# Synchronisation of the double-buffered key-normalisation scratch on the vector engine, inside the projection stage that also prepares the RWKV streams

A Trainium2 kernel in raw Bass, reviewed for correctness before it was run.

## The reference

~~~python
import jax, jax.numpy as jnp
from jax import lax
import numpy as np
D_MODEL = 1024
BATCH = 1
SEQ = 1024
DEPTH = 2
GRID_W = 64
CTX_LEN = 256
HEAD_DIM = 64
Q_BLOCK = 128
WINDOW = 128
ROPE_THETA = 10000.0
RMS_EPS = 1e-6
GN_EPS = 64e-5
N_EVEN = (DEPTH + 1) // 2
N_ODD = DEPTH // 2
A_HEADS = D_MODEL // (2 * HEAD_DIM)
A_KV_HEADS = A_HEADS // 4
B_HEADS = D_MODEL // (2 * HEAD_DIM)
B_LORA = 64
A_WIDTH = A_HEADS * HEAD_DIM
A_KV_WIDTH = A_KV_HEADS * HEAD_DIM
B_WIDTH = B_HEADS * HEAD_DIM
B_PROJ = 3 * B_WIDTH + 4 * B_LORA
EVEN_IN = A_WIDTH + 2 * A_KV_WIDTH + B_PROJ + A_WIDTH + B_WIDTH
EVEN_MIX = A_WIDTH + B_WIDTH
C_HEADS = D_MODEL // HEAD_DIM
C_KV_HEADS = C_HEADS // 4
C_WIDTH = C_HEADS * HEAD_DIM
C_KV_WIDTH = C_KV_HEADS * HEAD_DIM
ODD_IN = C_WIDTH + 2 * C_KV_WIDTH + C_WIDTH
kernel_name = 'hybrid_dit_gqa_rwkv7_swa_prefix'
def _rms(x, gain):
    xf = x.astype(jnp.float32)
    xf = xf * lax.rsqrt(jnp.mean(xf * xf, axis=-1, keepdims=True) + RMS_EPS)
    return xf.astype(x.dtype) * gain
def _heads(x, n):
    return x.reshape(x.shape[:-1] + (n, HEAD_DIM))
def _axial_rope(n_tokens, dtype):
    n_rows = n_tokens // GRID_W
    t = jnp.arange(n_rows * GRID_W)
    row = (t // GRID_W).astype(jnp.float32)
    col = (t % GRID_W).astype(jnp.float32)
    axis_dim = HEAD_DIM // 2
    inv = ROPE_THETA ** (-jnp.arange(0, axis_dim, 2, dtype=jnp.float32) / axis_dim)
    ang = jnp.concatenate([row[:, None] * inv, col[:, None] * inv], axis=-1)
    return jnp.cos(ang).astype(dtype), jnp.sin(ang).astype(dtype)
def _rope(x, cos, sin):
    x1, x2 = x[..., 0::2], x[..., 1::2]
    c, s = cos[None, :, None, :], sin[None, :, None, :]
    return jnp.stack([x1 * c - x2 * s, x1 * s + x2 * c], axis=-1).reshape(x.shape)
def _dense_attention(q, k, v):
    B, T, Hq, D = q.shape
    G = k.shape[2]
    R = Hq // G
    nb = T // Q_BLOCK
    scale = HEAD_DIM ** -0.5
    qb = jnp.moveaxis(q.reshape(B, nb, Q_BLOCK, G, R, D), 1, 0)
    def block(qi):
        s = jnp.einsum('bqgrd,bsgd->bgrqs', qi, k).astype(jnp.float32) * scale
        p = jax.nn.softmax(s, axis=-1).astype(v.dtype)
        return jnp.einsum('bgrqs,bsgd->bqgrd', p, v)
    o = lax.map(block, qb)
    return jnp.moveaxis(o, 0, 1).reshape(B, T, Hq * D)
def _window_attention(q, k, v, kc, vc, sink):
    B, T, Hq, D = q.shape
    G = k.shape[2]
    R = Hq // G
    L = kc.shape[1]
    nb = T // Q_BLOCK
    band = 3 * Q_BLOCK
    scale = HEAD_DIM ** -0.5
    pad = ((0, 0), (Q_BLOCK, Q_BLOCK), (0, 0), (0, 0))
    kp, vp = jnp.pad(k, pad), jnp.pad(v, pad)
    sink_b = jnp.broadcast_to(sink.reshape(G, R, 1, 1).astype(jnp.float32), (B, G, R, Q_BLOCK, 1))
    def block(i):
        start = i * Q_BLOCK
        qi = lax.dynamic_slice_in_dim(q, start, Q_BLOCK, axis=1).reshape(B, Q_BLOCK, G, R, D)
        ki = lax.dynamic_slice_in_dim(kp, start, band, axis=1)
        vi = lax.dynamic_slice_in_dim(vp, start, band, axis=1)
        qpos = start + jnp.arange(Q_BLOCK)
        kpos = start - Q_BLOCK + jnp.arange(band)
        mask = (kpos[None, :] >= 0) & (kpos[None, :] < T) & (jnp.abs(kpos[None, :] - qpos[:, None]) <= WINDOW)
        s_loc = jnp.einsum('bqgrd,bkgd->bgrqk', qi, ki).astype(jnp.float32) * scale
        s_loc = jnp.where(mask, s_loc, -jnp.inf)
        s_ctx = jnp.einsum('bqgrd,bmgd->bgrqm', qi, kc).astype(jnp.float32) * scale
        p = jax.nn.softmax(jnp.concatenate([s_loc, s_ctx, sink_b], axis=-1), axis=-1).astype(v.dtype)
        return (jnp.einsum('bgrqk,bkgd->bqgrd', p[..., :band], vi)
                + jnp.einsum('bgrqm,bmgd->bqgrd', p[..., band:band + L], vc))
    o = lax.map(block, jnp.arange(nb))
    return jnp.moveaxis(o, 0, 1).reshape(B, T, Hq * D)
def _context_attention(q, k, v, sink):
    B, L, Hq, D = q.shape
    G = k.shape[2]
    R = Hq // G
    scale = HEAD_DIM ** -0.5
    s = jnp.einsum('blgrd,bmgd->bgrlm', q.reshape(B, L, G, R, D), k).astype(jnp.float32) * scale
    if sink is not None:
        s = jnp.concatenate([s, jnp.broadcast_to(sink.reshape(G, R, 1, 1).astype(jnp.float32), (B, G, R, L, 1))], axis=-1)
    p = jax.nn.softmax(s, axis=-1)[..., :L].astype(v.dtype)
    return jnp.einsum('bgrlm,bmgd->blgrd', p, v).reshape(B, L, Hq * D)
def _rwkv_streams(p, mu, w0, w2, a0, a2, k_k, k_a):
    B, T = p.shape[:2]
    pp = jnp.pad(p, ((0, 0), (1, 1), (0, 0)))
    p = p + mu * (0.5 * (pp[:, :-2] + pp[:, 2:]) - p)
    r, k, v, zw, za = jnp.split(p, [B_WIDTH, 2 * B_WIDTH, 3 * B_WIDTH, 3 * B_WIDTH + 2 * B_LORA], axis=-1)
    zw = zw.reshape(B, T, 2, B_LORA)
    za = za.reshape(B, T, 2, B_LORA)
    w_log = -jax.nn.softplus(-(w0[:, None, None, :] + jnp.einsum('btdr,drc->dbtc', jnp.tanh(zw), w2))) - 0.5
    decay = jnp.exp(-jnp.exp(w_log.astype(jnp.float32))).astype(p.dtype)
    a = _heads(jax.nn.sigmoid(a0[:, None, None, :] + jnp.einsum('btdr,drc->dbtc', za, a2)), B_HEADS)
    kkf = _heads(k * k_k, B_HEADS).astype(jnp.float32)
    kk = (kkf / jnp.maximum(jnp.sqrt(jnp.sum(kkf * kkf, axis=-1, keepdims=True)), 1e-12)).astype(p.dtype)
    kmod = _heads(k, B_HEADS)[None] * (1 + (a - 1) * _heads(k_a, B_HEADS))
    return _heads(r, B_HEADS), _heads(decay, B_HEADS), kk, kk[None] * a, kmod, _heads(v, B_HEADS)
def _rwkv_bidir_scan(r, decay, kk, b, kmod, v, state0):
    def time_major(x):
        return jnp.moveaxis(jnp.stack([x[0], jnp.flip(x[1], axis=1)], axis=0), 2, 0)
    def both(x):
        return jnp.broadcast_to(x[None], (2,) + x.shape)
    xs = (time_major(both(r)), time_major(decay), time_major(both(kk)),
          time_major(b), time_major(kmod), time_major(both(v)))
    def step(S, inp):
        r_t, w_t, kk_t, b_t, k_t, v_t = inp
        S = (S * w_t[..., None, :]
             - jnp.einsum('dbhvk,dbhk->dbhv', S, kk_t)[..., None] * b_t[..., None, :]
             + v_t[..., None] * k_t[..., None, :])
        return S, jnp.einsum('dbhvk,dbhk->dbhv', S, r_t)
    S, y = lax.scan(step, state0, xs)
    y = jnp.moveaxis(y, 0, 2)
    return jnp.stack([y[0], jnp.flip(y[1], axis=1)], axis=0), S
def _rwkv_readout(y, r, kmod, v, rk, gn_w, gn_b):
    yf = y.astype(jnp.float32)
    mean = jnp.mean(yf, axis=-1, keepdims=True)
    var = jnp.mean(jnp.square(yf - mean), axis=-1, keepdims=True)
    yn = ((yf - mean) * lax.rsqrt(var + GN_EPS)).astype(y.dtype) * gn_w + gn_b
    bonus = jnp.sum(r[None] * kmod * rk, axis=-1, keepdims=True) * v[None]
    o = jnp.sum(yn + bonus, axis=0)
    return o.reshape(o.shape[:2] + (B_WIDTH,))
def _even_mixer(hx, hc, cos, sin, need_ctx, w_in, w_out, qn, kn, mu, w0, w2, a0, a2, k_k, k_a, rk, gn_w, gn_b):
    cuts = np.cumsum([A_WIDTH, A_KV_WIDTH, A_KV_WIDTH, B_PROJ, A_WIDTH]).tolist()
    qx, kx, vx, bx, gax, gbx = jnp.split(hx @ w_in, cuts, axis=-1)
    qc, kc, vc, bc, gac, gbc = jnp.split(hc @ w_in, cuts, axis=-1)
    qx = _rope(_rms(_heads(qx, A_HEADS), qn), cos, sin)
    kx = _rope(_rms(_heads(kx, A_KV_HEADS), kn), cos, sin)
    kc = _rms(_heads(kc, A_KV_HEADS), kn)
    vx, vc = _heads(vx, A_KV_HEADS), _heads(vc, A_KV_HEADS)
    oa_x = _dense_attention(qx, jnp.concatenate([kx, kc], axis=1), jnp.concatenate([vx, vc], axis=1))
    gn_w, gn_b = gn_w.reshape(B_HEADS, HEAD_DIM), gn_b.reshape(B_HEADS, HEAD_DIM)
    r_c, d_c, kk_c, b_c, km_c, v_c = _rwkv_streams(bc, mu, w0, w2, a0, a2, k_k, k_a)
    r_x, d_x, kk_x, b_x, km_x, v_x = _rwkv_streams(bx, mu, w0, w2, a0, a2, k_k, k_a)
    state0 = jnp.zeros((2, hx.shape[0], B_HEADS, HEAD_DIM, HEAD_DIM), hx.dtype)
    y_c, state_c = _rwkv_bidir_scan(r_c, d_c, kk_c, b_c, km_c, v_c, state0)
    y_x, _ = _rwkv_bidir_scan(r_x, d_x, kk_x, b_x, km_x, v_x, state_c)
    ob_x = _rwkv_readout(y_x, r_x, km_x, v_x, rk, gn_w, gn_b)
    out_x = jnp.concatenate([oa_x * jax.nn.silu(gax), ob_x * jax.nn.silu(gbx)], axis=-1) @ w_out
    if not need_ctx:
        return out_x, None
    oa_c = _context_attention(_rms(_heads(qc, A_HEADS), qn), kc, vc, None)
    ob_c = _rwkv_readout(y_c, r_c, km_c, v_c, rk, gn_w, gn_b)
    out_c = jnp.concatenate([oa_c * jax.nn.silu(gac), ob_c * jax.nn.silu(gbc)], axis=-1) @ w_out
    return out_x, out_c
def _odd_mixer(hx, hc, cos, sin, need_ctx, w_in, w_out, qn, kn, sink):
    cuts = np.cumsum([C_WIDTH, C_KV_WIDTH, C_KV_WIDTH]).tolist()
    qx, kx, vx, gx = jnp.split(hx @ w_in, cuts, axis=-1)
    if need_ctx:
        qc, kc, vc, gc = jnp.split(hc @ w_in, cuts, axis=-1)
    else:
        kc, vc = jnp.split(hc @ w_in[:, C_WIDTH:C_WIDTH + 2 * C_KV_WIDTH], 2, axis=-1)
    qx = _rope(_rms(_heads(qx, C_HEADS), qn), cos, sin)
    kx = _rope(_rms(_heads(kx, C_KV_HEADS), kn), cos, sin)
    kc = _rms(_heads(kc, C_KV_HEADS), kn)
    vc = _heads(vc, C_KV_HEADS)
    ox = _window_attention(qx, kx, _heads(vx, C_KV_HEADS), kc, vc, sink)
    out_x = (ox * jax.nn.silu(gx)) @ w_out
    if not need_ctx:
        return out_x, None
    oc = _context_attention(_rms(_heads(qc, C_HEADS), qn), kc, vc, sink)
    return out_x, (oc * jax.nn.silu(gc)) @ w_out
def setup_inputs(seed: int = 0) -> dict:
    key = jax.random.key(seed)
    ks = jax.random.split(key, 27)
    f32 = jnp.float32
    D = D_MODEL
    def nrm(k, shape, s):
        return jax.random.normal(k, shape, f32) * s
    return {
        'x': nrm(ks[0], (BATCH, SEQ, D), 1.0),
        'c': nrm(ks[1], (BATCH, D), 1.0),
        'ctx': nrm(ks[2], (BATCH, CTX_LEN, D), 1.0),
        'c_ctx': nrm(ks[3], (D,), 1.0),
        'w_mod': nrm(ks[4], (DEPTH, D, 3 * D), 0.5 * D ** -0.5),
        'b_mod': nrm(ks[5], (DEPTH, 3 * D), 0.01),
        'g_pre': 1.0 + nrm(ks[6], (DEPTH, D), 0.05),
        'g_post': 1.0 + nrm(ks[7], (DEPTH, D), 0.05),
        'w_in_even': nrm(ks[8], (N_EVEN, D, EVEN_IN), D ** -0.5),
        'w_out_even': nrm(ks[9], (N_EVEN, EVEN_MIX, D), EVEN_MIX ** -0.5),
        'qn_a': 1.0 + nrm(ks[10], (N_EVEN, HEAD_DIM), 0.05),
        'kn_a': 1.0 + nrm(ks[11], (N_EVEN, HEAD_DIM), 0.05),
        'mu_b': jax.random.uniform(ks[12], (N_EVEN, B_PROJ), f32, 0.1, 0.9),
        'w0_b': nrm(ks[13], (N_EVEN, 2, B_WIDTH), 0.5),
        'w2_b': nrm(ks[14], (N_EVEN, 2, B_LORA, B_WIDTH), B_LORA ** -0.5),
        'a0_b': nrm(ks[15], (N_EVEN, 2, B_WIDTH), 0.5),
        'a2_b': nrm(ks[16], (N_EVEN, 2, B_LORA, B_WIDTH), B_LORA ** -0.5),
        'kk_b': 0.85 + nrm(ks[17], (N_EVEN, B_WIDTH), 0.05),
        'ka_b': 1.0 + nrm(ks[18], (N_EVEN, B_WIDTH), 0.05),
        'rk_b': nrm(ks[19], (N_EVEN, B_HEADS, HEAD_DIM), 0.1),
        'gn_w_b': 1.0 + nrm(ks[20], (N_EVEN, B_WIDTH), 0.05),
        'gn_b_b': nrm(ks[21], (N_EVEN, B_WIDTH), 0.01),
        'w_in_odd': nrm(ks[22], (N_ODD, D, ODD_IN), D ** -0.5),
        'w_out_odd': nrm(ks[23], (N_ODD, C_WIDTH, D), C_WIDTH ** -0.5),
        'qn_c': 1.0 + nrm(ks[24], (N_ODD, HEAD_DIM), 0.05),
        'kn_c': 1.0 + nrm(ks[25], (N_ODD, HEAD_DIM), 0.05),
        'sink_c': nrm(ks[26], (N_ODD, C_HEADS), 0.5),
    }
def reference(x, c, ctx, c_ctx, w_mod, b_mod, g_pre, g_post, w_in_even, w_out_even, qn_a, kn_a,
              mu_b, w0_b, w2_b, a0_b, a2_b, kk_b, ka_b, rk_b, gn_w_b, gn_b_b,
              w_in_odd, w_out_odd, qn_c, kn_c, sink_c):
    cos, sin = _axial_rope(x.shape[1], x.dtype)
    for l in range(DEPTH):
        need_ctx = l < DEPTH - 1
        mod_x = jax.nn.silu(c) @ w_mod[l] + b_mod[l]
        mod_c = jax.nn.silu(c_ctx) @ w_mod[l] + b_mod[l]
        sh_x, sc_x, gt_x = jnp.split(mod_x[:, None, :], 3, axis=-1)
        sh_c, sc_c, gt_c = jnp.split(mod_c, 3, axis=-1)
        hx = _rms(x, g_pre[l]) * (1 + sc_x) + sh_x
        hc = _rms(ctx, g_pre[l]) * (1 + sc_c) + sh_c
        if l % 2 == 0:
            i = l // 2
            yx, yc = _even_mixer(hx, hc, cos, sin, need_ctx, w_in_even[i], w_out_even[i], qn_a[i], kn_a[i],
                                 mu_b[i], w0_b[i], w2_b[i], a0_b[i], a2_b[i], kk_b[i], ka_b[i], rk_b[i],
                                 gn_w_b[i], gn_b_b[i])
        else:
            j = l // 2
            yx, yc = _odd_mixer(hx, hc, cos, sin, need_ctx, w_in_odd[j], w_out_odd[j], qn_c[j], kn_c[j], sink_c[j])
        x = x + gt_x * _rms(yx, g_post[l])
        if need_ctx:
            ctx = ctx + gt_c * _rms(yc, g_post[l])
    return x
_drawn_inputs = setup_inputs
def setup_inputs(seed=0):
    import zlib
    import numpy as np
    out = dict(_drawn_inputs(seed))
    spreads = {}
    factors = {'g_post': 2.842,
     'qn_a': 8.0,
     'kn_a': 8.0,
     'kk_b': 6.764,
     'ka_b': 2.721,
     'gn_w_b': 4.337,
     'gn_b_b': 8.0,
     'qn_c': 8.0,
     'kn_c': 8.0,
     'sink_c': 8.0}
    for name, (base, spread) in spreads.items():
        noise = np.random.default_rng([zlib.crc32(name.encode()), seed]).standard_normal(out[name].shape)
        drawn = base * np.exp(spread * noise) if base else spread * noise
        out[name] = __import__('jax').numpy.asarray(drawn.astype(out[name].dtype))
    for name, factor in factors.items():
        out[name] = (out[name] * factor).astype(out[name].dtype)
    return out
~~~

## The kernel before

This version failed with a data race:

~~~text
RaceCondition: Single-core race (core 0)
WRITE(in0_norm) without proper synchronization with prior op READ(in0_norm) which is DVE instruction #188, but this WRITE is only synchronized with DVE instructions through #187.
Prior Instruction I-2909 : DVE TensorScalarPtr wait:S[in0_refined_k]>=3 out=[dt.float32@in0_kk_set+512:[[1280, 128], [1, 256]]] in=[dt.float32@in0_k_all_set+512:[[1280, 128], [1, 256]], dt.float32@in0_kkn_set:[[4, 128], [1, 1]], dt.float32@in0_norm_set:[[512, 128], [1, 256]]] op0=AluOpType.mult reverse0=False op1=AluOpType.mult reverse1=False apply_transpose=False is_tensor_scalar_addr=False is_scalar_tensor_tensor=True is_tensor_tensor_scan=False negate_second_output=False  update:S[in0_unit]++1
Current Instruction I-2912 : DVE TensorScalarPtr wait:S[in0_refined_k]>=3 out=[dt.float32@in0_norm_set:[[512, 128], [1, 256]]] in=[dt.float32@in0_side_set:[[512, 128], [1, 256]], 0.000000000000000000000001] op0=AluOpType.max reverse0=False op1=AluOpType.bypass reverse1=False apply_transpose=False is_tensor_scalar_addr=False is_scalar_tensor_tensor=False is_tensor_tensor_scan=False negate_second_output=False  update:S[in0_clamped]++1
~~~

Parts that the change does not touch are left out, as marked.

~~~python
from contextlib import ExitStack
import numpy as np
import concourse.bass as bass
from concourse import mybir
F32 = mybir.dt.float32
F32R = mybir.dt.float32r
ALU = mybir.AluOpType
ACT = mybir.ActivationFunctionType
AX = mybir.AxisListType.X
AXS = mybir.AxisListType.XY
P = 128
D = 1024
SEQ = 1024
CTX = 256
TOK = SEQ + CTX
NT = TOK // P
NTX = SEQ // P
NTC = CTX // P
KC = D // P
HD = 64
GRID_W = 64
WINDOW = 128
EPS = 1e-6
GN_EPS = 64e-5
AH, AKV = 8, 2
CH, CKV = 16, 4
BW = 512
PAIRS = BW // P
CHUNK = 64
NCH = TOK // CHUNK
BPROJ = 1792
NFC = BPROJ // P
LEVELS = 5
R = 4
SCALE = HD ** -0.5
DECAY = float(np.exp(-0.5))
NEG = -1e30
BLK = 256
C_ID = 0
C_ONES = C_ID + P
C_GRAM = C_ONES + P
C_LEV = C_GRAM + 2 * 2 * CHUNK
C_SUM = C_LEV + (LEVELS + 1) * P
C_SEL = C_SUM + HD
C_ALL = C_SEL + PAIRS * 8
C_HALF = C_ALL + P
C_ZERO = C_HALF + (LEVELS + 1) * CHUNK
C_ROT = C_ZERO + 16 * HD
C_COS = C_ROT + P
C_SIN = C_COS + TOK
# ... lines 51 to 83 left out
class Stage:
    def __init__(self, nc, name):
        self.nc, self.name, self.stack, self.signals = nc, name, ExitStack(), []
    def sb(self, name, shape, dt=F32):
        return self.stack.enter_context(self.nc.sbuf_tensor(f"{self.name}_{name}", shape, dt))
    def ps(self, name, shape):
        return self.stack.enter_context(self.nc.psum_tensor(f"{self.name}_{name}", shape, F32))
    def sem(self, name):
        self.signals.append(self.nc.alloc_semaphore(f"{self.name}_{name}"))
# ... lines 93 to 125 left out
def projected(nc, name, l, src_x, src_ctx, g_pre, mod, w, jobs, gains, consts, mu=None, modulate=None, decay=None):
    SEGS = ((0, 512), (512, 512), (SEQ, CTX))
    PADS = (1, 513, SEQ + 3)
    PW = TOK + 4
    NX, NA, NG = 3, 3, 3
# ... lines 131 to 133 left out
    NU = len(units)
# ... lines 135 to 155 left out
    LATE = [(0, 2 * D), (1, 0), (1, D), (1, 2 * D)] if modulate else []
    LATE_AT, NWL, QW = 6, 3, D // 4
    SG = 256
    NSG, PT = TOK // SG, SG // P
    items = [x for b in range(PAIRS) for x in [("N", b, s) for s in range(NSG)] + [
        ("X", b, s, d) for s in range(NSG) for d in range(2)]] if decay else []
    CLEAR_AT, N_AT = 36, 40
# ... lines 163 to 177 left out
    with Stage(nc, name) as st:
        early = ExitStack()
        def early_sb(n, shape, dt=F32):
            return early.enter_context(nc.sbuf_tensor(f"{name}_{n}", shape, dt)) if decay else st.sb(n, shape, dt)
        if modulate:
            with nc.sbuf_tensor(f"{name}_wm", [P, KC, 2 * D], F32) as wm, nc.sbuf_tensor(f"{name}_bias", [P, 512], F32) as bias:
# ... lines 184 to 256 left out
        if decay:
# ... lines 258 to 273 left out
            tot = st.sb("tot", [P, 2, 2, NT])
            (cleared, dc_in, z_in, tanhed, k_in, prepared, squared_k, squares_in, clamped, rooted_k, halved_k, newton, refined_k,
             unit, lora_w, lora_a, rate_t, rate_done, sig_done, summed_r, subtracted, exp_to, exp_from, exp_in, b_made, mixed_k,
             km_done, r_done, b_done, kd_done, a_done, bon_sum, bon_done, bon_stored, values_in, values_read, values_stored,
             totals) = st.sems(
                "cleared", "dc_in", "z_in", "tanhed", "k_in", "prepared", "squared_k", "squares_in", "clamped", "rooted_k",
                "halved_k", "newton", "refined_k", "unit", "lora_w", "lora_a", "rate_t", "rate_done", "sig_done", "summed_r",
                "subtracted", "exp_to", "exp_from", "exp_in", "b_made", "mixed_k", "km_done", "r_done", "b_done", "kd_done",
                "a_done", "bon_sum", "bon_done", "bon_stored", "values_in", "values_read", "values_stored", "totals")
# ... lines 283 to 304 left out
        with nc.Block() as block:
            @block.sync
            def _(sp):
# ... lines 308 to 370 left out
                def load_keys(b):
                    stored_mix(2 + 3 * b)
                    if b >= 1:
                        sp.wait_ge(unit, b * NSG)
                    sp.dma_start(k_all[:], rkvz[PAIRS + b]).then_inc(k_in, 16)
                def load_rkv(q):
# ... lines 377 to 401 left out
            def _(act):
# ... lines 403 to 484 left out
                def square_keys(b, s):
# ... lines 486 to 488 left out
                    if q >= 2:
                        act.wait_ge(squares_in, q - 1)
                        act.wait_ge(refined_k, q - 1)
                    act.activation(ksq[:, q % 2], k_all[:, s * SG:(s + 1) * SG], ACT.Square, scale=kkc[:, b:b + 1]).then_inc(squared_k, 1)
                def root_keys(b, s):
                    q = q_of(b, s)
                    act.wait_ge(clamped, q + 1)
                    if q >= 2:
                        act.wait_ge(refined_k, q - 1)
                    act.activation(root[:, q % 2], norm[:, q % 2], ACT.Abs_reciprocal_sqrt).then_inc(rooted_k, 1)
                    act.wait_ge(rooted_k, q + 1)
# ... lines 500 to 627 left out
                        pool.dma_start(dst, src).then_inc(h_stored[k % 2], 16)
                def store_out(u):
                    t0, n = seg(u)
                    s = out_rank[u] % NG
                    if kind[u] == "gate":
                        pool.wait_ge(gated, gate_rank[u] + 1)
                        pool.dma_start(job_of(u)["dst"][:, t0:t0 + n], outs[:, s, 0:n]).then_inc(out_stored[s], 16)
                    else:
                        pool.wait_ge(v_moved, value_rank[u] + 1)
                        pool.dma_start(job_of(u)["dst"][t0:t0 + n].rearrange("(t p) n -> p t n", p=P),
                                       outs[:, s, 0:n].rearrange("p (t n) -> p t n", n=P)).then_inc(out_stored[s], 16)
                def store_late(g):
                    lay, col = LATE[g]
                    pool.wait_ge(l_added, g + 1)
                    for q in range(4):
                        pool.dma_start(mod[lay][:, col + q * QW:col + (q + 1) * QW], res[32 * q:32 * q + 2, 0:QW]).then_inc(l_stored, 16)
                def clear():
                    for s in range(2):
                        pool.wait_ge(h_stored[s], issued[s])
                    pool.wait_ge(l_stored, len(LATE) * 64)
                    pool.memset(carry[:], 1.0).then_inc(cleared, 1)
                    pool.wait_ge(cleared, 1)
                    pool.memset(carry[:, 0, ::CHUNK], 0.0).then_inc(cleared, 1)
                    pool.memset(carry[:, 1, CHUNK - 1::CHUNK], 0.0).then_inc(cleared, 1)
                    pool.memset(halves[:], 0.5).then_inc(prepared, 1)
                def store_streams(b, s, d):
                    n = n_of(b, s, d)
                    pool.wait_ge(r_done, n + 1)
                    pool.wait_ge(b_done, n + 1)
                    pool.wait_ge(kd_done, n + 1)
                    pool.wait_ge(a_done, n + 1)
                    pool.dma_start(streams[d][b][:, s * PT:(s + 1) * PT], streams_out[:, d]).then_inc(s_stored[d], 16)
                    if d == 1:
                        pool.wait_ge(bon_done, q_of(b, s) + 1)
                        pool.dma_start(bonus[b][:, s * SG:(s + 1) * SG], bon[:]).then_inc(bon_stored, 16)
                add(0)
                add(1)
                for what, i in order:
                    g, k = late(index_of[what, i])
                    if k == KC:
                        store_late(g)
                    if decay and what == "U" and i == CLEAR_AT:
                        clear()
                    if what == "T":
                        if i + 2 < NT:
                            add(i + 2)
                        continue
                    if is_kind(i - 1, "rope"):
                        cosines(i - 1)
                    if is_kind(i - 2, "rope"):
                        rotate(i - 2)
                    if is_kind(i - 1, "mix") and i - 1 in ends:
                        neighbours(ends[i - 1])
                    if is_kind(i - 2, "mix") and i - 2 in ends:
                        store_mix(ends[i - 2])
                    if is_kind(i - 2, "gate") or is_kind(i - 3, "value"):
                        for u in (i - 3, i - 2):
                            if is_kind(u, "value" if u == i - 3 else "gate"):
                                store_out(u)
                    if is_kind(i - 3, "rope"):
                        store_heads(i - 3)
                    for t in slots(what, i):
                        if item(t - 1)[0] == "X":
                            store_streams(*item(t - 1)[1:])
                n_mix = sum(job["kind"] == "mix" for job in jobs)
                n_out = sum(k in ("gate", "value") for k in kind)
                if mu is not None:
                    for s in range(2):
                        pool.wait_ge(m_stored[s], len(range(s, n_mix, 2)) * 32)
                for s in range(2):
                    pool.wait_ge(h_stored[s], issued[s])
                for s in range(NG):
                    pool.wait_ge(out_stored[s], len(range(s, n_out, NG)) * 16)
                if decay:
                    for d in range(2):
                        pool.wait_ge(s_stored[d], PAIRS * NSG * 16)
                    pool.wait_ge(bon_stored, PAIRS * NSG * 16)
            @block.vector
            def _(dve):
                def gains_of(r):
                    dve.wait_ge(gp_in, 16)
                    dve.wait_ge(gains_in[r], 32)
                    dve.scalar_tensor_tensor(gain[:, r], gain[:, r], 1.0, gp, ALU.add, ALU.mult).then_inc(gained, 1)
                    dve.wait_ge(gained, r + 1)
                def first(t):
                    s = t % NX
                    dve.wait_ge(rooted, t + 1)
                    if t >= NX:
                        dve.wait_ge(scaled, t - NX + 1)
                    dve.reciprocal(rstd[:, s:s + 1], rt[:, s:s + 1]).then_inc(inverted, 1)
                    dve.wait_ge(inverted, t + 1)
                    if t >= NX:
                        dve.wait_ge(turned, t - NX + 1)
                    dve.scalar_tensor_tensor(xn[:, s], x[:, s], rstd[:, s:s + 1], gain[:, which_of(t)], ALU.mult, ALU.mult
                                             ).then_inc(scaled, 1)
                def keep_low(t):
                    part = (slice(None), slice(None), slice(t * P, (t + 1) * P))
                    dve.wait_ge(high, t + 1)
                    dve.tensor_tensor(lo[part], tr[t % 2], hi[part].bitcast(F32), ALU.subtract).then_inc(low, 1)
                def split(j):
                    s = j % 2
                    dve.wait_ge(w_in[s], (j // 2 + 1) * 16)
                    if j >= 2:
                        dve.wait_ge(summed, last_of[j - 2] + 1)
                    dve.tensor_copy(whi[:, s], raw[:, s]).then_inc(w_high, 1)
                    dve.wait_ge(w_high, j + 1)
                    dve.tensor_tensor(wlo[:, s], raw[:, s], whi[:, s].bitcast(F32), ALU.subtract).then_inc(w_low, 1)
                def gate(u):
                    _, n = seg(u)
                    s = out_rank[u] % NG
                    dve.wait_ge(sig, gate_rank[u] + 1)
                    if out_rank[u] >= NG:
                        dve.wait_ge(out_stored[s], out_rank[u] // NG * 16)
                    dve.scalar_tensor_tensor(outs[:, s, 0:n], xs[:, xs_rank[u] % 2, 0:n], 1.0, acc[u % NA][:, 0:n], ALU.add, ALU.mult).then_inc(gated, 1)
                def mix_job(j):
                    m, b = mix_rank[j], jobs[j]["b"]
                    dve.wait_ge(taken, taken_rank[last_of[j]] + 1)
                    if m >= 2:
                        dve.wait_ge(m_stored[m % 2], m // 2 * 32)
                    dve.tensor_scalar(mix[:, m % 2], pad[:, m % 2, 1:PW - 1], keep[:, b:b + 1], None, ALU.mult).then_inc(kept, 1)
                    dve.wait_ge(kept, m + 1)
                    dve.wait_ge(neared, m + 1)
                    dve.scalar_tensor_tensor(mix[:, m % 2], near[:], half[:, b:b + 1], mix[:, m % 2], ALU.mult, ALU.add).then_inc(mixed, 1)
                def refine(u):
                    t0, n = seg(u)
                    k = rope_rank[u]
                    dve.wait_ge(measured, k + 1)
                    if k >= 1:
                        dve.wait_ge(rotated, k)
                    dve.tensor_tensor(hu[:, 0:n], sw[:, 0:n], table[:, 2, t0:t0 + n], ALU.mult).then_inc(swapped, 1)
                    dve.wait_ge(h_squared, k + 1)
                    dve.scalar_tensor_tensor(hz[:, 0, 0:n], ms[:, 0:n], HD * EPS, hz[:, 0, 0:n], ALU.add, ALU.mult).then_inc(halved, 1)
                    dve.wait_ge(halved, k + 1)
                    dve.scalar_tensor_tensor(hr[:, 0, 0:n], hz[:, 0, 0:n], -1.5, hr[:, 0, 0:n], ALU.add, ALU.mult).then_inc(refined, 1)
                def head_low(u):
                    _, n = seg(u)
                    k = rope_rank[u]
                    dve.wait_ge(split_hi, k + 1)
                    if k >= 2:
                        dve.wait_ge(h_stored[k % 2], rope_stored[k])
                    dve.tensor_tensor(ls[:, k % 2, 0:n], ho[:, 0:n], hs[:, k % 2, 0:n].bitcast(F32), ALU.subtract).then_inc(split_lo, 1)
                def norm_heads(u):
                    _, n = seg(u)
                    k = rope_rank[u]
                    dve.wait_ge(rotated, k + 1)
                    dve.wait_ge(refined, k + 1)
                    if k >= 1:
                        dve.wait_ge(split_lo, k)
                    dve.tensor_tensor(ho[:, 0:n], ht[:, k % 2, 0:n], hr[:, 0, 0:n], ALU.mult).then_inc(normed, 1)
                def tables():
                    dve.wait_ge(loaded, 112)
                    dve.tensor_scalar(ncol[:], gcol[:], -1.0, None, ALU.mult).then_inc(readied, 1)
                    dve.wait_ge(readied, 3 if mu is not None else 2)
                    dve.wait_ge(table_in, 48)
                    for q in range(2):
                        dve.tensor_scalar(rot[:, q], rot[:, q], ncol[:, q:q + 1], None, ALU.mult).then_inc(tabled, 1)
                        dve.tensor_scalar(table[:, q], table[:, q], ncol[:, q:q + 1], None, ALU.mult).then_inc(tabled, 1)
                if modulate:
                    dve.wait_ge(m_sig, 1)
                    dve.wait_ge(padded, 1)
                    dve.tensor_tensor(sl[:, :, 0:2].rearrange("p k a -> p a k"), cc[:], sg[:], ALU.mult).then_inc(silu, 1)
                    dve.wait_ge(bias_in, 64)
                    dve.wait_ge(m_summed, 1)
                    dve.tensor_tensor(res[:], acc[0][:], bias[:], ALU.add).then_inc(m_added, 1)
                    split(0)
                    split(1)
                def add_late(g):
                    dve.wait_ge(l_summed, (g + 1) * KC)
                    dve.wait_ge(lbias_in, len(LATE) * 64)
                    dve.wait_ge(l_stored, g * 64) if g else dve.wait_ge(m_stored_all, 64)
                    dve.tensor_tensor(res[:, 0:QW], side[:, 0:QW], lbias[:, g], ALU.add).then_inc(l_added, 1)
                def prepare():
                    dve.wait_ge(dc_in, 160)
                    dve.tensor_scalar(kkn[:], kkc[:], -1.0, None, ALU.mult).then_inc(prepared, 1)
                    dve.tensor_scalar(kan[:], kac[:], -0.5, 1.0, ALU.mult, ALU.add).then_inc(prepared, 1)
                    dve.tensor_scalar(w0h[:], w0h[:], 0.5, None, ALU.mult).then_inc(prepared, 1)
                    dve.tensor_scalar(a0h[:], a0h[:], 0.5, None, ALU.mult).then_inc(prepared, 1)
                    dve.wait_ge(prepared, 5)
                    dve.tensor_scalar(kac[:], kac[:], 0.5, None, ALU.mult).then_inc(prepared, 1)
                    dve.wait_ge(prepared, 6)
                    dve.wait_ge(cleared, 3)
                def clamp(b, s):
                    q = q_of(b, s)
                    dve.wait_ge(squares_in, q + 1)
                    if q >= 2:
                        dve.wait_ge(refined_k, q - 1)
                    dve.tensor_scalar(norm[:, q % 2], side[:, 0:SG], 1e-24, None, ALU.max).then_inc(clamped, 1)
                def unit_keys(b, s):
                    q, cols = q_of(b, s), slice(s * SG, (s + 1) * SG)
                    h = q % 2
                    dve.wait_ge(halved_k, q + 1)
                    dve.tensor_tensor(norm[:, h], norm[:, h], ksq[:, h], ALU.mult).then_inc(newton, 1)
                    dve.wait_ge(newton, q + 1)
                    dve.scalar_tensor_tensor(norm[:, h], norm[:, h], -1.5, root[:, h], ALU.add, ALU.mult).then_inc(refined_k, 1)
                    dve.wait_ge(refined_k, q + 1)
                    if b >= 1:
                        dve.wait_ge(a_done, n_of(b - 1, s, 1) + 1)
                    dve.scalar_tensor_tensor(kk[:, cols], k_all[:, cols], kkn[:, b:b + 1], norm[:, h], ALU.mult, ALU.mult).then_inc(unit, 1)
                def sums(b, s, d):
                    n = n_of(b, s, d)
                    h = n % 2
                    back = slice(None, None, 1 if d == 0 else -1)
                    dve.wait_ge(rate_done, n + 1)
                    if n >= 2:
                        dve.wait_ge(b_done, n - 1)
                        dve.wait_ge(kd_done, n - 1)
                        dve.wait_ge(a_done, n - 1)
                    dve.tensor_tensor_scan(cum[:, h, back], carry[:, d, back], rate[:, h, back], 0.0, ALU.mult, ALU.add).then_inc(summed_r, 1)
                    dve.wait_ge(summed_r, n + 1)
                    dve.tensor_tensor(before[:, h], cum[:, h], rate[:, h], ALU.subtract).then_inc(subtracted, 1)
                def products(b, s, d):
                    n, q, cols = n_of(b, s, d), q_of(b, s), slice(s * SG, (s + 1) * SG)
                    h, to, kept_ = n % 2, streams_out[:, d], rkv[:, q_of(b, s) % 2]
                    def by_tile(ap):
                        return ap.rearrange("p (t n) -> p t n", n=P)
                    dve.wait_ge(sig_done, n + 1)
                    dve.wait_ge(unit, q + 1)
                    dve.scalar_tensor_tensor(b_[:], sigs[:, h], 1.0, kk[:, cols], ALU.add, ALU.mult).then_inc(b_made, 1)
                    if d == 0 and q >= 1:
                        dve.wait_ge(bon_sum, q)
                    dve.tensor_scalar(km[:, d], sigs[:, h], kac[:, b:b + 1], kan[:, b:b + 1], ALU.mult, ALU.add).then_inc(mixed_k, 1)
                    dve.wait_ge(mixed_k, n + 1)
                    dve.wait_ge(rkv_in[q % 2], (q // 2 + 1) * 16)
                    dve.tensor_tensor(km[:, d], km[:, d], kept_[:, 1], ALU.mult).then_inc(km_done, 1)
                    if q >= 1:
                        dve.wait_ge(s_stored[d], q * 16)
                    dve.wait_ge(exp_to, n + 1)
                    dve.tensor_tensor(to[:, :, 0:P], by_tile(kept_[:, 0]), by_tile(e_to[:]), ALU.mult).then_inc(r_done, 1)
                    dve.wait_ge(exp_in, n + 1)
                    dve.tensor_tensor(to[:, :, P:2 * P], by_tile(kk[:, cols]), by_tile(before[:, h]), ALU.mult).then_inc(a_done, 1)
                    dve.wait_ge(exp_from, n + 1)
                    dve.wait_ge(b_made, n + 1)
                    dve.scalar_tensor_tensor(to[:, :, 2 * P:3 * P], by_tile(b_[:]), 0.5, by_tile(cum[:, h]), ALU.mult, ALU.mult).then_inc(b_done, 1)
                    dve.wait_ge(km_done, n + 1)
                    dve.tensor_tensor(to[:, :, 3 * P:4 * P], by_tile(km[:, d]), by_tile(cum[:, h]), ALU.mult).then_inc(kd_done, 1)
                def bonus_of(b, s):
                    q = q_of(b, s)
                    if q >= 1:
                        dve.wait_ge(bon_stored, q * 16)
                    dve.tensor_tensor(bon[:], km[:, 0], km[:, 1], ALU.add).then_inc(bon_sum, 1)
                    dve.wait_ge(bon_sum, q + 1)
                    dve.scalar_tensor_tensor(bon[:], rkv[:, q % 2, 0], rkc[:, b:b + 1], bon[:], ALU.mult, ALU.mult).then_inc(bon_done, 1)
                def slot(t):
                    if t == 0:
                        prepare()
                    if item(t)[0] == "N":
                        clamp(*item(t)[1:])
                    if item(t)[0] == "X":
                        sums(*item(t)[1:])
                    if item(t - 1)[0] == "N":
                        unit_keys(*item(t - 1)[1:])
                    if item(t - 1)[0] == "X":
                        products(*item(t - 1)[1:])
                        if item(t - 1)[3] == 1:
                            bonus_of(*item(t - 1)[1:3])
                gains_of(0)
                first(0)
                if not modulate:
                    split(0)
                first(1)
                if not modulate:
                    split(1)
                for what, i in order:
                    g, k = late(index_of[what, i])
                    if k == KC:
                        add_late(g)
                    if what == "T":
                        if i == 2:
                            gains_of(1)
                            if mu is not None:
                                dve.wait_ge(mu_in, 16)
                                dve.tensor_scalar(keep[:], mus[:], -1.0, 1.0, ALU.mult, ALU.add).then_inc(mu_done, 1)
                                dve.tensor_scalar(half[:], mus[:], 0.5, None, ALU.mult).then_inc(mu_done, 1)
                        if i + 2 < NT:
                            first(i + 2)
                        keep_low(i)
                        continue
                    if mu is not None and i == 1:
                        dve.wait_ge(mu_done, 2)
                    if is_kind(i - 1, "gate"):
                        gate(i - 1)
                    if i - 1 in ends and ends[i - 1] + 2 < len(jobs):
                        split(ends[i - 1] + 2)
                    if is_kind(i - 1, "rope") and rope_rank[i - 1] == 0:
                        tables()
                    if is_kind(i - 2, "mix") and i - 2 in ends:
                        mix_job(ends[i - 2])
                    if is_kind(i - 2, "rope"):
                        refine(i - 2)
                    if is_kind(i - 3, "rope"):
                        head_low(i - 3)
                    if is_kind(i - 2, "rope"):
                        norm_heads(i - 2)
                    for t in slots(what, i):
                        slot(t)
            @block.tensor
            def _(pe):
                if modulate:
                    pe.wait_ge(silu, 1)
                    for k in range(KC):
                        pe.wait_ge(wm_in[k], 16)
                        for q in range(4):
                            last = pe.matmul(acc[0][32 * q:32 * q + 32, :], sl[:, k, :], wm[:, k, q * 512:(q + 1) * 512],
                                             start=(k == 0), stop=(k == KC - 1))
                    last.then_inc(m_summed, 1)
                pe.wait_ge(ident_in, 16)
                def turn(t):
                    pe.wait_ge(shifted, t + 1)
                    if t >= 2:
                        pe.wait_ge(low, t - 1)
                    for k in range(KC):
                        last = pe.transpose(tr[t % 2][:, k, :], xn[:, t % NX, k * P:(k + 1) * P], ident[:])
                    last.then_inc(turned, 1)
                def product(u):
                    t0, n = seg(u)
                    j = units[u][0]
                    pe.wait_ge(w_low, j + 1)
                    pe.wait_ge(low, min(NT, (t0 + n) // P))
                    if u >= NA:
                        v = u - NA
                        if kind[v] == "gate":
                            pe.wait_ge(gated, gate_rank[v] + 1)
                        else:
                            pe.wait_ge(taken, taken_rank[v] + 1)
                    split_products(pe, acc[u % NA][:, 0:n], lambda k: whi[:, j % 2, k, :], lambda k: wlo[:, j % 2, k, :],
                                   lambda k: hi[:, k, t0:t0 + n], lambda k: lo[:, k, t0:t0 + n]).then_inc(summed, 1)
                def measure(u):
                    _, n = seg(u)
                    k = rope_rank[u]
                    pe.wait_ge(tabled, 4)
                    pe.wait_ge(taken, taken_rank[u] + 1)
                    if k >= 1:
                        pe.wait_ge(halved, k)
                    pe.matmul(ms[:, 0:n], block1[:], hsq[:, k % 2, 0:n], start=True, stop=True)
                    pe.matmul(sw[:, 0:n], rot[:, job_of(u)["which"]], xs[:, xs_rank[u] % 2, 0:n], start=True, stop=True).then_inc(measured, 1)
                def turn_back(u):
                    _, n = seg(u)
                    k = value_rank[u]
                    pe.wait_ge(taken, taken_rank[u] + 1)
                    if k >= 1:
                        pe.wait_ge(v_moved, k)
                    for c in range(n // P):
                        last = pe.transpose(vt[:, c * P:(c + 1) * P], xs[:, xs_rank[u] % 2, c * P:(c + 1) * P], ident[:])
                    last.then_inc(v_turned, 1)
                def late_sums(g, k):
                    m = g * KC + k
                    pe.wait_ge(wl_in[m % NWL], (m // NWL + 1) * 16)
                    if k == 0 and g >= 1:
                        pe.wait_ge(l_added, g)
                    for q in range(4):
                        last = pe.matmul(side[32 * q:32 * q + 32, 0:QW], sl[:, k, :], wl[:, m % NWL, q * QW:(q + 1) * QW],
                                         start=(k == 0), stop=(k == KC - 1))
                    last.then_inc(l_summed, 1)
                def side_free():
                    if used["N"]:
                        pe.wait_ge(clamped, used["N"])
                    if used["V"]:
                        pe.wait_ge(values_read, used["V"])
                def squares(b, s):
                    q = q_of(b, s)
                    side_free()
                    pe.wait_ge(squared_k, q + 1)
                    pe.matmul(side[:, 0:SG], block1[:], ksq[:, q % 2], start=True, stop=True).then_inc(squares_in, 1)
                    used["N"] = q + 1
                def loras(b, s, d):
                    n, cols = n_of(b, s, d), slice(s * SG, (s + 1) * SG)
                    h, pair = n % 2, slice(b * P, (b + 1) * P)
                    half, other = slice(d * HD, (d + 1) * HD), slice((1 - d) * HD, (2 - d) * HD)
                    if n >= 2:
                        pe.wait_ge(rate_t, n - 1)
                        pe.wait_ge(sig_done, n - 1)
# ... lines 999 to 1033 left out
def chunked_scan(nc, streams, wcs, vtok, consts, ydir):
    NU = 8
    NG = NT * 2
    ORDER = ([NTX, NTX + 1] + list(range(NTX)), [NTX + 1, NTX] + list(range(NTX))[::-1])
    with Stage(nc, "scan") as st:
# ... lines 1039 to 1044 left out
        L = [st.sb(f"L{s}", [P, 2, 2, 4 * P]) for s in range(2)]
        V = [st.sb(f"V{s}", [P, 2, 2 * P]) for s in range(6)]
        RI = [st.sb(f"RI{s}", [P, NU, P]) for s in range(2)]
        LA = [st.sb(f"LA{s}", [P, NU, 2, HD]) for s in range(2)]
        LB = st.sb("LB", [P, NU, HD])
        DG = st.sb("DG", [P, NU, HD])
        AV = [st.sb(f"AV{s}", [P, NU, P]) for s in range(3)]
        off = [st.sb(f"off{s}", [P, LEVELS, NU, HD]) for s in range(2)]
        X = [st.sb(f"X{s}", [P, NU, HD]) for s in range(2)]
        XT = [st.sb(f"XT{s}", [P, NU, HD]) for s in range(3)]
        Y = [st.sb(f"Y{s}", [P, NU, HD]) for s in range(2)]
        PD = [st.sb(f"PD{s}", [P, NU, P]) for s in range(2)]
        YO = [st.sb(f"YO{s}", [P, 2, 4, HD]) for s in range(2)]
        EQ = [st.sb(f"EQ{s}", [P, NU, P]) for s in range(2)]
        U = [st.sb(f"U{s}", [P, NU, 2, P]) for s in range(4)]
# ... lines 1060 to 1071 left out
        def half_of(c):
            return slice(c * HD, (c + 1) * HD)
        def unit(h, d, g):
            return h * 4 + d * 2 + g
        def under_way(eng, period):
# ... lines 1077 to 1086 left out
        with nc.Block() as block:
            @block.sync
            def _(sp):
# ... lines 1090 to 1099 left out
                def load_reads(j):
                    s, r = j % 2, j % 2
                    for d in range(2):
                        for g in range(2):
                            for c in range(2):
                                sp.dma_start(
                                    RI[s][half_of(c), unit(0, d, g):NU:4, half_of(c)],
                                    streams[d, 2 * r + g, :, tile(j, d), c * CHUNK:(c + 1) * CHUNK].rearrange(
                                        "(h k) n -> k h n", h=2)).then_inc(r_in[s], 16)
# ... lines 1109 to 1123 left out
                for s in range(2):
                    for c in range(2):
                        for h in range(2):
                            for d in range(2):
                                u = unit(h, d, 0)
                                sp.dma_start(RI[s][half_of(c), u:u + 2, half_of(1 - c)],
                                             consts[0:HD, C_ID:C_ID + HD][:, None, :].to_broadcast([HD, 2, HD])).then_inc(eyes_in, 16)
# ... lines 1131 to 1324 left out
            def _(pe):
# ... lines 1326 to 1462 left out
                def z(j, x):
# ... lines 1464 to 1471 left out
                    for h in range(2):
                        for g in range(2):
                            for n in range(3):
                                for d in range(2):
                                    u, half = unit(h, d, g), half_of(x ^ d)
                                    for o in range(2):
                                        to, cols = sums[d][half_of(o), x, h * 2 + g, :], half_of(o)
# ... lines 1479 to 1531 left out
def attention(nc, name, qst, kst, vrows, consts, orows, ngroups, units, edge=None, sink=None, prepare=None):
    window = edge is not None
    UN, NTURN, NP_, NSLOT = len(units), 4, 6, 6
    AHEAD = 2
# ... lines 1536 to 1541 left out
    LEAD = 3 * max(len(x) for x in tiles_of) // 2 if not window else 10
    HW = HD + 1
# ... lines 1544 to 1554 left out
    with Stage(nc, name) as st:
# ... lines 1556 to 1558 left out
        K = st.sb("K", [P, ngroups, TOK], F32R)
        KL = st.sb("KL", [P, ngroups, TOK], F32R)
        V = st.sb("V", [P, NT, ngroups, HW])
        Q = st.sb("Q", [P, NSLOT, R * P], F32R)
        QM = st.sb("QM", [P, NSLOT, R * P], F32R)
# ... lines 1564 to 1594 left out
        NCONST = 4 if window else 2
        START = -LEAD
# ... lines 1597 to 1832 left out
def closing(nc, name, l, orows, gates, tiles, sides, w_hi, w_lo, consts, g_post, mod, rwkv=None):
    N = len(tiles)
    nh = 2 * BW // HD
    OW = BW if rwkv else D
    NL, NG = 4, 3
    with Stage(nc, name) as st:
# ... lines 1839 to 1859 left out
        NCONST = 1
        if rwkv:
            ydir, vtok, bonus, gn_w, gn_b = rwkv
            NCONST = 4
# ... lines 1864 to 2106 left out
def hybrid_layers(nc, a, out):
    def scratch(name, *shape):
        return nc.dram_tensor(name, shape, F32).ap()
    mod = scratch("mod", 2, 2, 3 * D)
    QC, QKV, KV1 = AH * HD, (AH + 2 * AKV) * HD, 2 * CKV * HD
    GA = QKV + BPROJ
# ... lines 2113 to 2125 left out
    def weight_halves():
        return (nc.sbuf_tensor(f"{n}{nc.next_id()}", [P, KC, D], F32R) for n in ("w_hi", "w_lo"))
# ... lines 2128 to 2153 left out
    with nc.sbuf_tensor("sl", [P, KC, 32], F32) as sl:
# ... lines 2155 to 2184 left out
INPUTS = ("x", "c", "ctx", "c_ctx", "w_mod", "b_mod", "g_pre", "g_post", "w_in_even", "w_out_even", "qn_a", "kn_a",
          "mu_b", "w0_b", "w2_b", "a0_b", "a2_b", "kk_b", "ka_b", "rk_b", "gn_w_b", "gn_b_b",
          "w_in_odd", "w_out_odd", "qn_c", "kn_c", "sink_c")
def kernel(**inputs):
# ... lines 2189 to 2196 left out
    for name, v in arrays.items():
        feeds[f"in_{name}"] = v
        args[name] = nc.dram_tensor(f"in_{name}", v.shape, _mybir.dt.from_np(v.dtype), kind="ExternalInput").ap()
    out = nc.dram_tensor("out", (1, SEQ, D), F32, kind="ExternalOutput").ap()
# ... lines 2201 to 2204 left out
~~~

## The change

The projection stage overlaps its matmuls with RWKV stream preparation. Key norms are clamped, inverse-rooted with one Newton step, and multiplied into unit keys, using two alternating halves of `norm`. The change makes the clamp that refills a half wait for the semaphore of the unit-key product, the last operation that reads that half two groups earlier. This gives the vector engine's reuse of `norm` an explicit order while keeping the two-deep pipeline.

~~~diff
--- before.py
+++ after.py
@@ -809,9 +809,9 @@
                 def clamp(b, s):
                     q = q_of(b, s)
                     dve.wait_ge(squares_in, q + 1)
                     if q >= 2:
-                        dve.wait_ge(refined_k, q - 1)
+                        dve.wait_ge(unit, q - 1)
                     dve.tensor_scalar(norm[:, q % 2], side[:, 0:SG], 1e-24, None, ALU.max).then_inc(clamped, 1)
                 def unit_keys(b, s):
                     q, cols = q_of(b, s), slice(s * SG, (s + 1) * SG)
                     h = q % 2
~~~

## The check

The check is the build for the chip, then a run in the instruction-level simulator with its race detector on. The run must end, and the outputs must be finite and agree with the reference within bounds. The ways it can end:

A. it passes
B. a data race: two accesses to the same memory (SBUF, PSUM or DRAM) that nothing orders, a PSUM bank conflict among them
C. a semaphore race: a wait that different increments can meet, or an increment or clear that is not ordered with a wait and can change what the wait sees
D. deadlock or hang: instructions wait on each other for ever, whether the build finds the cycle, the simulator stops, or the run times out
E. NaN or inf turns up in an output or on the way
F. wrong values: finite, but they differ from the reference by more than the check allows
G. a read of memory that was never written or still holds another tile's data, or an access out of bounds
H. the build refuses the kernel: no space, an operand or instruction that the hardware rules do not allow, or a check of the builder such as low-precision accumulation
I. the chip stops the program with an error

## The review, before the run

**The changed wait.** `clamp(q)` writes `norm[:, q % 2]`. The last reader of that half is the final product of `unit_keys(q-2)`, which raises `unit` to q-1. `dve.wait_ge(unit, q - 1)` therefore names exactly that read. For the reported pair, q = 4, it waits for 3, which is the product of q = 2.

ACT's read of `norm` in `root_keys(q-2)` is also behind it, through `rooted_k`, `halved_k` and `newton`.

**Deadlock on the new wait.** From s = 2 of a block on, slot t issues `clamp(q)` and then `unit_keys(q-1)`, so `unit_keys(q-2)` was issued in slot t-1; for s = 0 and 1 of a later block it was issued earlier still. DVE waits only on its own earlier work. For b >= 1 the product also waits on `a_done` of block b-1, which is issued earlier too.

**Semaphore.** `unit` is raised only by this product, once per group. SP (`b * NSG`), `products` (q+1) and now `clamp` wait on it. The counts agree over 20 groups.

**Other N-item buffers.**
- `ksq`: `square_keys` waits for `squares_in` and `refined_k` at q-1, covering the PE and Newton reads. Safe.
- `root`: last DVE reader is the refine step; `refined_k` q-1 covers it. Safe.
- `side`: `side_free` waits for `clamped`. Safe.
- `k_all`: the load waits for `unit` at b*NSG. Safe.
- `kk`: the overwrite waits for `a_done` of (b-1, s, 1), issued after `b_made`. Safe.

**X items, which come after the reported stop.**
- `cum` and `before` are double-buffered, and `sums(n)` waits for `b_done`, `kd_done` and `a_done` at n-1. Safe.
- `km`: `kd_done` through `sums`, plus `bon_sum`. Safe.
- `streams_out` and `bon`: guarded by `s_stored` and `bon_stored`. Safe.

**Least trusted place: `b_`.** It has one buffer. `products(n)` rewrites it with `dve.scalar_tensor_tensor(b_[:], sigs[:, h], ...)`, after waiting only for `sig_done` n+1 and `unit` q+1. Its previous reader is the `b_done` operation of `products(n-1)`, on the same engine.

Usually `sums(n+1)` runs first in the same slot and waits for `b_done` >= n, which happens to cover that read. After the last X of a block there is no such call. Ten X items per block put these gaps at n = 9, 19, 29 and 39.

At n = 9 the slot's item is N(1,0). DVE runs `clamp(5)` and then `products(9)`. The last `sums(9)` waited for `b_done` >= 8, which covers only `products(7)`. Inside `products(8)` the self-waits reach `km_done`, which precedes the `b_done` operation. `clamp(5)` waits for `squares_in` 6 and `unit` 4, neither of which follows it.

ACT's likely wait before refilling `e_to` is `r_done`, also before `b_done`. The `s_stored` wait comes after `b_` is written, and for d = 1 it concerns n = 7.

The reported race has the same shape: a DVE read, then a DVE write, ordered only through the instruction before the read. The Trainium skill's VectorE page likewise says the pipeline drain is no data-visibility fence.

A self-wait in between would close the gap by accident, such as `w_high` in `split` or `kept` in `mix_job`. That may be why q = 2 and 3 were not reported. At n = 39 no later X or new weight split is likely to help. Only a wait in the omitted ACT code, ahead of `sig_done`, could close all four. `sigs` is double-buffered, so that wait would naturally reach only n-2.

**Numerics and space.** The formula, shapes and allocations are unchanged. The sign is right: `(norm - 1.5) * root` is negative and `kkn` is negated.

Chances: A 33, B 53, C 2, D 4, E 1, F 4, G 1, H 1, I 1.

Forecast: B.

## The result

The version failed with a data race.

~~~text
RaceCondition: Single-core race (core 0)
WRITE(in0_b_) without proper synchronization with prior op READ(in0_b_) which is DVE instruction #297, but this WRITE is only synchronized with DVE instructions through #295.
Prior Instruction I-3189 : DVE TensorScalarPtr wait:S[in0_b_made]>=9 out=[dt.float32@in0_streams_out_set+256:[[2048, 128], [512, 2], [1, 128]]] in=[dt.float32@in0_b__set:[[256, 128], [1, 256]], 0.5, dt.float32@in0_cum_set:[[512, 128], [1, 256]]] op0=AluOpType.mult reverse0=False op1=AluOpType.mult reverse1=False apply_transpose=False is_tensor_scalar_addr=False is_scalar_tensor_tensor=True is_tensor_tensor_scan=False negate_second_output=False  update:S[in0_b_done]++1
Current Instruction I-3197 : DVE TensorScalarPtr wait:S[in0_unit]>=5 out=[dt.float32@in0_b__set:[[256, 128], [1, 256]]] in=[dt.float32@in0_sigs_set+256:[[512, 128], [1, 256]], 1, dt.float32@in0_kk_set+1024:[[1280, 128], [1, 256]]] op0=AluOpType.add reverse0=False op1=AluOpType.mult reverse1=False apply_transpose=False is_tensor_scalar_addr=False is_scalar_tensor_tensor=True is_tensor_tensor_scan=False negate_second_output=False  update:S[in0_b_made]++1
~~~

## The repair

A later version passed the same check. Against the failing version:

~~~diff
--- before.py
+++ after.py
@@ -836,18 +836,21 @@
                     dve.wait_ge(summed_r, n + 1)
                     dve.tensor_tensor(before[:, h], cum[:, h], rate[:, h], ALU.subtract).then_inc(subtracted, 1)
                 def products(b, s, d):
                     n, q, cols = n_of(b, s, d), q_of(b, s), slice(s * SG, (s + 1) * SG)
                     h, to, kept_ = n % 2, streams_out[:, d], rkv[:, q_of(b, s) % 2]
                     def by_tile(ap):
                         return ap.rearrange("p (t n) -> p t n", n=P)
                     dve.wait_ge(sig_done, n + 1)
                     dve.wait_ge(unit, q + 1)
+                    if n >= 1:
+                        dve.wait_ge(b_done, n)
+                        dve.wait_ge(kd_done, n)
                     dve.scalar_tensor_tensor(b_[:], sigs[:, h], 1.0, kk[:, cols], ALU.add, ALU.mult).then_inc(b_made, 1)
                     if d == 0 and q >= 1:
                         dve.wait_ge(bon_sum, q)
                     dve.tensor_scalar(km[:, d], sigs[:, h], kac[:, b:b + 1], kan[:, b:b + 1], ALU.mult, ALU.add).then_inc(mixed_k, 1)
                     dve.wait_ge(mixed_k, n + 1)
                     dve.wait_ge(rkv_in[q % 2], (q // 2 + 1) * 16)
                     dve.tensor_tensor(km[:, d], km[:, d], kept_[:, 1], ALU.mult).then_inc(km_done, 1)
                     if q >= 1:
                         dve.wait_ge(s_stored[d], q * 16)
~~~

## Why

The fault is in `products`. The scratch `b_` has one buffer, and `dve.scalar_tensor_tensor(b_[:], sigs[:, h], ...)` rewrites it after waiting only for `sig_done` n+1 and `unit` q+1. Neither semaphore is raised by the previous reader of `b_`, which is the operation that raises `b_done` in the previous trip.

The message fixes the trips. The reader carries `wait:S[in0_b_made]>=9`, so n + 1 = 9 and n = 8. Its output offset 256 within `streams_out` is the 2P column start with d = 0.

The writer carries `wait:S[in0_unit]>=5`, so q = 4. With five groups per block this is b = 0, s = 4, which agrees with `kk` at offset 1024 = 4 * 256. Its `sigs` half is the odd one. It is therefore X item 9 (s = 4, d = 1), the last X of block 0.

For n = 1 to 8 the same slot first issues `sums(n+1)`, whose `dve.wait_ge(b_done, n - 1)` means at least n for that call. This covers the read in `products(n-1)`, so the single buffer is protected by a wait meant for `cum`.

After X item 9 the list continues with N(1, 0). That slot issues `clamp(5)` and then `products(9)`, with no `sums`. The last `sums` was `sums(9)`, which asked for `b_done` 8 and so reached only `products(7)`. `clamp(5)` waits for `squares_in` 6 and `unit` 4, neither raised by the `b_done` operation of `products(8)`.

The tool finds the write ordered through #295 while the read is #297. `products` issues `km_done`, `r_done`, `a_done` and `b_done` in that order. If the numbers count only datapath operations, #295 is `r_done`; if a stand-alone wait such as `exp_from` is counted, it is `a_done`.

Either lies past `km_done`, the furthest of the self-waits inside `products(8)`. The extra knowledge must have come back through another engine. The message does not name that route.

The edited wait in `clamp` did its work. `clamp(5)` precedes `products(9)` in code, and the `norm` race is no longer reported. The `b_` fault was already there, and the earlier stop at `clamp` hid it.

In the repair, `dve.wait_ge(b_done, n)` under `if n >= 1` removes the fault. At n = 9 it asks for 9, which includes the increment of `products(8)`. It applies on every trip from n = 1, so the three other block ends (n = 19, 29, 39) are covered too. It is a completion wait on the actual reader, so it cures the missing order. It cannot deadlock on itself, because DVE issued that reader earlier.

`dve.wait_ge(kd_done, n)` does not name a reader of `b_`: that operation reads `km[:, d]` and `cum`. The previous readers of the same `km` half are the operations of trip n-2, already covered by `sums(n)`, and the sum in `bonus_of` of the previous group, already covered by `bon_sum`. The printed code shows no hazard that needs this line. As `kd_done` follows `b_done` on DVE, it might have sufficed by itself. Each line alone was not run.

The evidence does not show whether the later block ends would have been reported, since the run stopped at the first.

## On a chip

Harm on a chip looks unlikely and nothing shown measures it: reader and writer are both on DVE, and at least the `kd_done` operation and `clamp(5)` lie between them in code. The Trainium skill's VectorE page measured stale same-engine reads after writes and found that one intervening DVE operation removed them. It does not measure a write after a read, so safety here is an inference.

## The review in hindsight

The forecast was right, and so was the place. The deciding step was to ask which wait normally protects the single `b_`, to find that it was `sums(n+1)`, and then to look for slots that have no `sums`. Counting ten X items per block gave n = 9 as the first such slot, and the message shows exactly `products(8)` against `products(9)`.

The guess that ACT brings order only up to `r_done` agrees with #295 if only datapath operations are numbered, but the message does not prove it. The remark that a self-wait in `split` or `mix_job` may explain why q = 2 and 3 were not reported earlier remains unproved.

## What to carry to other kernels

When a race report is repaired, walk the other scratch buffers on the same engine for the same shape, because the detector stops at its first finding and may hide the next. For each single buffer, name the wait that covers its last reader. If that wait belongs to a neighbouring function, check the trips where that function is not called, such as the last item of a block. Program order on DVE did not satisfy the detector in either run; check that the wait names the reader itself, or something that cannot complete before that reader has.
